# A change to a kernel

A Trainium2 kernel in Tile. Each change is traced through the code before it is run; then its result is given, and at the end why.

## The inputs

From the reference program:

~~~python
D_MODEL = 1024
BATCH = 1
SEQ = 512
DEPTH = 1
GRID_W = 64
CTX_LEN = 256
HEAD_DIM = 64
N_HEADS = 16
N_KV_HEADS = 4
GROUP = N_HEADS // N_KV_HEADS
ATTN_W = N_HEADS * HEAD_DIM
KV_W = N_KV_HEADS * HEAD_DIM
WINDOW = 128
ATTN_BLOCK = 128
ATTN_SCALE = HEAD_DIM ** -0.5
ROPE_BASE = 10000.0
ROPE_PAIRS = HEAD_DIM // 4
POOL_WINDOWS = (2, 4, 8, 16)
N_POOL_GROUPS = len(POOL_WINDOWS)
POOL_W = D_MODEL
POOL_GROUP_W = POOL_W // N_POOL_GROUPS
IN_W = ATTN_W + 2 * KV_W + POOL_W + 2 * D_MODEL
SPLIT_POINTS = (ATTN_W, ATTN_W + KV_W, ATTN_W + 2 * KV_W,
                ATTN_W + 2 * KV_W + POOL_W, ATTN_W + 2 * KV_W + POOL_W + D_MODEL)
N_EXPERTS = 32
TOP_K = 4
D_FF = D_MODEL
SWIGLU_ALPHA = 1.702
SWIGLU_LIMIT = 7.0
EXPERT_BLOCK = 128
NORM_EPS = 1e-5
NEG_INF = -1e30
kernel_name = 'hybrid_dit_gqa_pool_moe_block'
_drawn_inputs = setup_inputs
def setup_inputs(seed: int = 0) -> dict:
    key = jax.random.key(seed)
    ks = jax.random.split(key, 24)
    def nrm(k, shape, scale):
        return jax.random.normal(k, shape, jnp.float32) * scale
    D = D_MODEL
    return {
        'x': nrm(ks[0], (BATCH, SEQ, D), 1.0),
        'c': nrm(ks[1], (BATCH, D), 1.0),
        'ctx': nrm(ks[2], (BATCH, CTX_LEN, D), 1.0),
        'c_ctx': nrm(ks[3], (D,), 1.0),
        'w_ada': nrm(ks[4], (DEPTH, D, 6 * D), 0.5 * D ** -0.5),
        'b_ada': nrm(ks[5], (DEPTH, 6 * D), 0.02),
        'norm1_g': 1.0 + nrm(ks[6], (DEPTH, D), 0.02),
        'norm2_g': 1.0 + nrm(ks[7], (DEPTH, D), 0.02),
        'w_in': nrm(ks[8], (DEPTH, D, IN_W), D ** -0.5),
        'b_in': nrm(ks[9], (DEPTH, IN_W), 0.02),
        'attn_sink': nrm(ks[10], (DEPTH, N_HEADS), 0.5),
        'w_pool': nrm(ks[11], (DEPTH, N_POOL_GROUPS, POOL_GROUP_W, POOL_GROUP_W), POOL_GROUP_W ** -0.5),
        'pool_scale': 1.0 + nrm(ks[12], (DEPTH, POOL_W), 0.02),
        'w_attn_br': nrm(ks[13], (DEPTH, ATTN_W, D), ATTN_W ** -0.5),
        'w_pool_br': nrm(ks[14], (DEPTH, POOL_W, D), POOL_W ** -0.5),
        'w_out': nrm(ks[15], (DEPTH, D, D), D ** -0.5),
        'w_router': nrm(ks[16], (DEPTH, D, N_EXPERTS), D ** -0.5),
        'b_router': nrm(ks[17], (DEPTH, N_EXPERTS), 0.01),
        'w_gu': nrm(ks[18], (DEPTH, N_EXPERTS, D, 2 * D_FF), D ** -0.5),
        'b_gu': nrm(ks[19], (DEPTH, N_EXPERTS, 2 * D_FF), 0.02),
        'w_down': nrm(ks[20], (DEPTH, N_EXPERTS, D_FF, D), D_FF ** -0.5),
        'b_down': nrm(ks[21], (DEPTH, N_EXPERTS, D), 0.02),
        'final_g': 1.0 + nrm(ks[22], (D,), 0.02),
    }
def setup_inputs(seed=0):
    import zlib
    import numpy as np
    out = dict(_drawn_inputs(seed))
    spreads = {}
    factors = {'ctx': 3.335,
     'norm1_g': 8.0,
     'norm2_g': 19.682,
     'b_in': 6.552,
     'attn_sink': 8.0,
     'pool_scale': 7.963,
     'b_router': 48.84,
     'b_gu': 42.091,
     'b_down': 64.0,
     'final_g': 8.326}
    for name, (base, spread) in spreads.items():
        noise = np.random.default_rng([zlib.crc32(name.encode()), seed]).standard_normal(out[name].shape)
        drawn = base * np.exp(spread * noise) if base else spread * noise
        out[name] = __import__('jax').numpy.asarray(drawn.astype(out[name].dtype))
    for name, factor in factors.items():
        out[name] = (out[name] * factor).astype(out[name].dtype)
    return out
~~~

## The kernel

This version passes the check below. Parts that the changes do not touch are left out, as marked.

~~~python
from functools import partial
from contextlib import ExitStack
import numpy as np
import concourse.bass as bass
import concourse.tile as tile
from concourse import mybir
from concourse._compat import with_exitstack
F32 = mybir.dt.float32
F32R = mybir.dt.float32r
BF = mybir.dt.bfloat16
I32 = mybir.dt.int32
U32 = mybir.dt.uint32
AF = mybir.ActivationFunctionType
ALU = mybir.AluOpType
AX = mybir.AxisListType
P = 128
D = 1024
L = 512
LC = 256
KT = D // P
NT = L // P
NTC = LC // P
HD = 64
NKV = 4
GRP = 4
SCALE = HD ** -0.5
EPS = 1e-5
NE = 32
TOPK = 4
CAP = 96
# ... lines 31 to 38 left out
OQ, OK, OV, OU, OGA, OGP = 0, 1024, 1280, 1536, 2560, 3584
# ... lines 40 to 60 left out
def body(ctx, tc, x, c, cx, c_ctx, w_ada, b_ada, norm1_g, norm2_g, w_in, b_in, attn_sink, w_pool,
# ... lines 62 to 70 left out
    w_gu, b_gu, w_down, b_down = w_gu[0], b_gu[0], w_down[0], b_down[0]
    out = out[0]
    cp = ctx.enter_context(tc.tile_pool(name="cp", bufs=1))
    sp = ctx.enter_context(tc.tile_pool(name="sp", bufs=1))
    wk = ctx.enter_context(tc.tile_pool(name="wk", bufs=1))
    ps = ctx.enter_context(tc.tile_pool(name="ps", bufs=1, space=bass.MemoryType.PSUM))
    dp = ctx.enter_context(tc.tile_pool(name="dp", bufs=1, space=bass.MemoryType.DRAM))
    def slot(i, shape, dt, name):
        return sp.tile(shape, dt, tag=f"s{i}", name=name)
    wac = {"i": 0}
    def wa(shape, dt, name, i=None):
# ... lines 82 to 84 left out
        return wk.tile(shape, dt, tag=f"wa{i}", bufs=1, name=name)
    def wb(shape, dt, name):
        return wk.tile(shape, dt, tag="wb", bufs=5, name=name)
    def small(shape, dt, name, bufs=4):
        return wk.tile(shape, dt, tag=f"sm_{name}", bufs=bufs, name=name)
    def ps_s(name):
        return ps.tile([P, 1024], F32, tag="S", bufs=2, name=name)
    def ps_b(tag, name):
        return ps.tile([P, 512], F32, tag=tag, bufs=2 if tag == "PT" else 1, name=name)
    rr = {"i": 0, "tags": ("PT", "PV", "PT", "PJ")}
    def ps_any(name):
        rr["i"] += 1
        return ps_b(rr["tags"][rr["i"] % len(rr["tags"])], name)
    def split(hi, lo, raw, eng="act"):
        if eng == "act":
            act.copy(hi, raw)
        elif eng == "pool":
            pool.tensor_copy(hi, raw)
        else:
            dve.tensor_copy(hi, raw)
        dve.tensor_sub(lo, raw, hi.bitcast(F32))
    def mm3(o, lh, ll, rh, rl, n, last=True, first=True):
        k = 0
        for i in range(n):
            for a, b in ((lh, rh), (ll, rh), (lh, rl)):
                pe.matmul(o, a(i), b(i), start=first and k == 0, stop=last and k == 3 * n - 1)
                k += 1
    jp = cp.tile([P, P], I32, name="jp")
    pool.iota(jp, pattern=[[1, P]], base=0, channel_multiplier=-1)
    ident = cp.tile([P, P], F32, name="ident")
    dve.tensor_scalar(ident, jp, 0.0, None, op0=ALU.is_equal)
    ss = cp.tile([P, 6], F32, name="ss")
# ... lines 117 to 131 stand in the diff
        return lambda k: hx[v][k // 4][:, k % 4, :]
    ring = {"r": 0}
    RD = (9, 10)
    def load_w(src, name):
        raw = slot(RD[ring["r"] % len(RD)], [P, KT, 256], F32, name)
        ring["r"] += 1
        nc.sync.dma_start(raw, src.rearrange("(k p) n -> p k n", p=P))
        return raw
    def hw(shape, dt, name):
        return wk.tile(shape, dt, tag="hw", bufs=4, name=name)
    def halves(raw, m, eng="act"):
        hi = hw([P, KT, P], F32R, "whi")
        lo = hw([P, KT, P], F32R, "wlo")
        split(hi, lo, raw[:, :, m * P:(m + 1) * P], eng)
# ... lines 146 to 154 left out
    ones1 = onesf[0:1, :]
# ... lines 156 to 160 left out
    bv = wk.tile([1, 256], F32, tag="tv", bufs=1, name="bv")
# ... lines 162 to 164 left out
    def roped(pt, off, m, nm, t=None, t2=None):
        if t is None:
            t, t2 = wb([P, L], F32, "rope_t"), wb([P, L], F32, "rope_s")
        act.activation(t, pt, AF.Identity, bias=bcol(off, m), scale=1.0)
# ... lines 169 to 183 left out
    def x_load(i):
        src = x if i < 2 else cx
        r0 = i * 256 if i < 2 else 0
        nc.sync.dma_start(xt[i], src[r0:r0 + 256].rearrange("(t p) n -> p t n", p=P))
    def wada_load(j):
        for part in (1, 0):
            i = (13, 14, 15, "wa", "wa")[(2 * j + 1 - part) % 5]
            raw = wa([P, KT, 256], F32, "wada") if i == "wa" else slot(i, [P, KT, 256], F32, "wada")
            c0 = part * D + j * 256
            nc.sync.dma_start(raw, w_ada[:, c0:c0 + 256].rearrange("(k p) n -> p k n", p=P))
            wad[j, part] = raw
    def norm1(i):
        for j in range(2):
            jk = hw([P, D], F32, "junk")
# ... lines 198 to 202 left out
    def gemv(j):
        raw = wad.pop((j, 1))
# ... lines 205 to 211 left out
        pr = [hw([P, 4, 256], F32, "gemp") for i in range(2)]
        for i in range(2):
            ks = slice(4 * i, 4 * i + 4)
# ... lines 215 to 222 left out
        for part in (1, 0) if j == 0 else (0,):
# ... lines 224 to 233 left out
        mrow, pt, k0 = adt.pop(j), hts[2 * j], 2 * j
# ... lines 235 to 241 left out
        for part in (1, 0):
# ... lines 243 to 251 left out
    def ht(k):
        pt = hts[k] = ps_s("hT")
# ... lines 254 to 256 left out
        pt = hts.pop(k)
# ... lines 258 to 266 left out
    def v_part(j):
        if j == 0:
            vps.extend(ps_b(t, "vps") for t in ("PT", "PT", "PV"))
        for t in range(NT + NTC):
# ... lines 271 to 273 left out
            for k in (2 * j, 2 * j + 1):
                hv = [hxa(v)(k)[:, t * P:(t + 1) * P] if t < NT else hc[v][:, k, (t - NT) * P:(t - NT + 1) * P]
# ... lines 276 to 343 left out
        pt = ps_s("kps")
# ... lines 345 to 367 left out
        pt = ps_b("PJ" if m else "PV", "qps")
# ... lines 369 to 378 left out
    def ada_load(q, s_):
        c0 = 2 * D + q * 256
        raw = slot(s_, [P, KT, 256], F32, "wada2")
# ... lines 382 to 394 left out
    def ada_out(q, raw):
        part, cc = divmod(q, 4)
        o = wb([1, 256], F32, "adab")
        nc.sync.dma_start(o, b_ada[0:1, 2 * D + q * 256:2 * D + (q + 1) * 256])
        pt = ps_b("PT", "adaps")
# ... lines 400 to 402 left out
    def att_scores(S, qs, g, n, h, lo_b, nl):
# ... lines 404 to 406 left out
        for a, b in ((0, min(2, nl)), (2, nl)):
# ... lines 408 to 410 left out
            ks = slice((lo_b + a) * P, (lo_b + b) * P)
# ... lines 412 to 417 left out
    def unit(u):
# ... lines 419 to 421 left out
        return dict(g=g, n=n, lo=lo_b, nl=nl, nk=NTC + nl, W=LC + nl * P,
                    prob=wa([P, GRP, 640], F32, "prob"), den=small([P, GRP], F32, "den"),
                    nm=small([P, GRP], F32, "nm"), es=small([P, GRP], F32, "es"))
# ... lines 425 to 439 left out
    def a_exp(U, h, S):
        hd, W, nmh = GRP * U["g"] + h, U["W"], U["nm"][:, h:h + 1]
        act.activation(U["prob"][:, h, 0:W], S[:, 0:W], AF.Exp, bias=nmh, scale=SCALE,
                       accum_out=U["den"][:, h:h + 1])
# ... lines 444 to 449 left out
        U["ph", j] = wk.tile([P, L], F32R, tag="ph", bufs=3, name="ph")
        act.copy(U["ph", j], U["tp", j])
    def b_lo(U, j):
        pl = wk.tile([P, L], F32R, tag="pl", bufs=3, name="pl")
# ... lines 454 to 459 left out
        vv, ph, pl = U.pop(("pq", j))
# ... lines 461 to 463 left out
        U["tv"] = wk.tile([64, L], F32, tag="tv", bufs=1, name="tv")
        act.copy(U["tv"], U["o"][64:128, :])
    def b_out2(U):
        U["ot"] = wk.tile([P, 2, P], F32, tag="ot", bufs=1, name="ot")
# ... lines 468 to 470 left out
            dve.tensor_add(U["ot"][par * 64:par * 64 + 64], o4[0:64, par], t4[:, par])
# ... lines 472 to 482 left out
    acol = cp.tile([P, 24], F32, name="acol")
# ... lines 484 to 494 left out
            def f():
                z = wb([P, L], F32, "gzt")
                act.activation(z, pt, AF.Identity, bias=bcol(off, m), scale=1.0)
                nc.sync.dma_start(gz[i], z)
# ... lines 499 to 543 left out
        pt = ps_b("PT", "adaps")
# ... lines 545 to 552 left out
        pt = ps_b("PT", "adaT2")
# ... lines 554 to 560 left out
    tiles, srcs = [], []
# ... lines 562 to 588 left out
        def f():
            pool.tensor_sub(lo[:, k], src, hi[:, k].bitcast(F32))
            if part == 1 and m == 1:
                s_load(r + 2)
            wdone[i] = wdone.get(i, 0) + 1
# ... lines 594 to 623 left out
    at = [None] * NKV
# ... lines 625 to 650 left out
        st = stream()
# ... lines 652 to 759 left out
        raw = load_w(w_in[:, OU + g * 256:OU + (g + 1) * 256], "wu_")
        wpr = wk.tile([P, 2, 256], F32, tag="pl", bufs=3, name="wpr")
        nc.sync.dma_start(wpr, w_pool[g].rearrange("(k p) n -> p k n", p=P))
        wph = wk.tile([P, 2, 256], F32R, tag="ph", bufs=3, name="wph")
        wpl = wk.tile([P, 2, 256], F32R, tag="pl", bufs=3, name="wpl")
# ... lines 765 to 794 left out
    g1b, s2b, t2b = rowb[0][:, 0], rowb[0][:, 1], rowb[1][:, 0]
    mg0 = [slot(("17a", "17b")[v], [P, 2, L], F32R, f"mg0{v}") for v in range(2)]
    mg = [slot(18 + i, [P, 2, 2, L], F32R, f"mg{i}") for i in range(2)]
    mgx = [[wk.tile([P, L], F32R, tag=("ph", "pl")[v], bufs=3, name="mgx") for m in range(2)]
           for v in range(2)]
    def mga(k, v):
        if k < 2:
            return mg0[v][:, k, :]
        return mg[k // 2 - 1][:, v, k % 2, :] if k < 6 else mgx[v][k - 6]
# ... lines 804 to 817 left out
    ws, wsh, wor = [None] * 4, [None] * 4, []
# ... lines 819 to 822 left out
        raw = slot(2 + i, [P, KT, 256], F32, "wo")
# ... lines 824 to 831 left out
    raw, braw, sgs = None, br_load(0), br_gate(0)
    adas = {NADA: ada_load(NADA, 2), NADA + 1: ada_load(NADA + 1, 3)}
    for dst, part in ((g1b, 2), (t2b, 3)):
# ... lines 835 to 845 left out
        pt = ps_any("brps")
# ... lines 847 to 871 left out
    if "po" in dbg:
        for g in range(4):
            nc.sync.dma_start(dbg["po"][g], po[g].bitcast(F32))
        for k in range(8):
            for v in range(2):
                nc.sync.dma_start(dbg["mg"][v, :, k, :], mga(k, v).bitcast(F32))
        for i in range(2):
            nc.sync.dma_start(dbg["rowb"][i], rowb[i])
        return
    h2d = dp.tile([L, D], F32, name="h2d")
    acc = dp.tile([L, D], F32, name="acc")
    for j in range(2):
        wo_split(3, j)
# ... lines 885 to 892 stand in the diff
    iota32 = cp.tile([P, NE], F32, name="iota32")
    pool.iota(iota32, pattern=[[1, NE]], base=0, channel_multiplier=0, allow_small_or_imprecise_dtypes=True)
    iota128 = cp.tile([P, P], F32, name="iota128")
    pool.iota(iota128, pattern=[[1, P]], base=1, channel_multiplier=0, allow_small_or_imprecise_dtypes=True)
    pcol = cp.tile([NE, 1], F32, name="pcol")
    pool.iota(pcol, pattern=[[0, 1]], base=0, channel_multiplier=1, allow_small_or_imprecise_dtypes=True)
    tokc = cp.tile([P, NT], F32, name="tokc")
    pool.iota(tokc, pattern=[[P, NT]], base=-int(BIG), channel_multiplier=1,
              allow_small_or_imprecise_dtypes=True)
    lstr = cp.tile([P, P], BF, name="lstr")
    dve.tensor_scalar(lstr, jp, 0.0, None, op0=ALU.is_gt)
    onesb = cp.tile([P, P], BF, name="onesb")
    pool.memset(onesb, 1.0)
    igs = cp.tile([P, NE], I32, name="igs")
    gts = cp.tile([P, NE], F32, name="gts")
    Mb = cp.tile([P, NT, NE], BF, name="Mb")
    G = cp.tile([P, NT, NE], F32, name="G")
    rank1 = cp.tile([P, NT, NE], F32, name="rank1")
    ss4 = cp.tile([P, NT, 4], F32, name="ss4")
    ss2 = cp.tile([P, NT], F32, name="ss2")
    rs2 = cp.tile([P, NT], F32, name="rs2")
    X1, H2, TK = [None] * NT, [None] * NT, [None] * NT
    ht = slot(16, [P, 2, KT, P], F32, "h2T")
    def w_load(t):
        xh = slot(13 + t % 3, [P, 2, D], F32, "xh")
        X1[t], H2[t] = xh[:, 0], xh[:, 1]
        nc.sync.dma_start(X1[t], x[t * P:(t + 1) * P])
# ... lines 920 to 996 stand in the diff
        tmp = wb([P, TOPK, NE], F32, "tabR")
        dve.tensor_mul(tmp, oh4, rank1[:, t, None, :].to_broadcast([P, TOPK, NE]))
# ... lines 999 to 1037 stand in the diff
        i = RS[mr["r"] % len(RS)]
        mr["r"] += 1
        raw = wa([P, 2, D], F32, "mw", 1) if i == "wa1" else slot(i, [P, 2, D], F32, "mw")
        nc.sync.dma_start(raw, src)
        return raw
    def hi_tile():
        mr["h"] += 1
        return slot(HS[(mr["h"] - 1) % len(HS)], [P, 2, D], F32R, "mwh")
    def lo_tile():
        mr["l"] += 1
        return slot(LS[(mr["l"] - 1) % len(LS)], [P, 2, D], F32R, "mwl")
    def msplit(raw):
        hi, lo = hi_tile(), lo_tile()
        split(hi, lo, raw)
        return hi, lo
    selm = cp.tile([P, NE], F32R, name="selm")
    dve.tensor_add(selm, ident[:, 0:NE], ident[:, NE:2 * NE])
    xgb = [hw([P, D], F32, f"xgb{i}") for i in range(2)]
    for i in range(2):
        pool.memset(xgb[i][0:CAP], 0.0)
    g2r = hw([P, D], F32, "g2r")
    nc.sync.dma_start(g2r, bc_row(adad[3], D))
    ltok = cp.tile([P, 1], F32, name="ltok")
    def gather(ig):
        xg = xgb[mr["x"] % 2][0:CAP]
        mr["x"] += 1
        pool.indirect_dma_start(out=xg, out_offset=None, in_=h2d,
                                in_offset=bass.IndirectOffsetOnAxis(ap=ig, axis=0),
                                bounds_check=L - 1, oob_is_err=False)
        return xg
    def dyn_gather(dr, dc):
        oh = wk.tile([P, NT, CAP], F32R, tag="ph", bufs=3, name="oh")
        for t in range(NT):
            pool.tensor_scalar(oh[:, t, :], iota128[:, 0:CAP], dr[:, t:t + 1], None, op0=ALU.is_equal)
        sl = ps_b("PT", "slps")
# ... lines 1073 to 1076 left out
        gt = small([P, 1], F32, "gt")[0:CAP]
# ... lines 1078 to 1080 left out
        pt = ps_b("PT", "trps")
# ... lines 1082 to 1084 left out
    def prep_x(xg, i, xT):
        ks = slice(4 * i, 4 * i + 4)
        trans_split(xg[:, i * L:(i + 1) * L], xT[:, 0, ks, :], xT[:, 1, ks, :])
    def new_xT():
        return wa([P, 2, KT, CAP], F32R, "xT", 0)
    def mm_chunk(os_, lhs, w, first, last, by_half=False):
# ... lines 1091 to 1094 left out
        seen, left = set(), [x[3] for x in seq]
        for k, a, b, j in seq:
            left.remove(j)
            pe.matmul(os_[j], lhs(a, k), b[:, k, j * L:(j + 1) * L], start=first and j not in seen,
                      stop=last and j not in left)
            seen.add(j)
    def scatter(y, iscat):
# ... lines 1102 to 1130 stand in the diff
        if isinstance(e, int):
            return src[e, rows, c0:c0 + D].rearrange("(k p) n -> p k n", p=P)
        return src[bass.ds(e, 1), rows, c0:c0 + D].rearrange("o (k p) n -> p (o k) n", p=P)
    bg = {}
    def bg_load():
        bg["r"] = slot(18, [P, 2 * D], F32, "bgr")
        pool.memset(bg["r"][2 * NE:], 0.0)
        for i in range(2):
            nc.sync.dma_start(bg["r"][i * NE:(i + 1) * NE, :], b_gu)
    def bg_hi():
        bg["h"] = slot(15, [P, 2 * D], F32R, "bgh")
        act.copy(bg["h"], bg["r"])
    def bg_lo():
        hl = slice(NE, 2 * NE)
        dve.tensor_sub(bg["h"][hl], bg["r"][hl], bg["h"][hl].bitcast(F32))
    def sbias(e):
        def f(o, c0):
            pe.matmul(o, selm[:, e:e + 1].to_broadcast([P, CAP]), bg["h"][:, c0:c0 + L], start=False,
                      stop=True)
        return f
    def chunk_mm(st, kind, kk, w):
        first, last = kk == 0, kk == 3
        if kind == "d":
            if first:
                st["dn"] = [ps_b(("PV", "PJ")[q], "dn")[0:CAP] for q in range(2)]
            mm_chunk(st["dn"], lambda a, k: st["aT"][kk // 2][:, a, kk % 2 * 2 + k, :], w, first, last,
                     last and st is ST[-1])
            return
        if first:
            st[kind] = ps_s("gu")[0:CAP, :]
        halves_ = [st[kind][:, j * L:(j + 1) * L] for j in range(2)]
        mm_chunk(halves_, lambda a, k: st["xT"][:, a, 2 * kk + k, :], w, first, False)
        if last:
            for j in range(2):
                st["bias"](halves_[j], (D if kind == "l" else 0) + j * L)
    def f_gm(st):
        gs = slot(13, [P, 2, D], F32, "gs")
# ... lines 1168 to 1185 left out
    def f_y(st, n):
        if n == 0:
            st["y"] = hw([P, D], F32, "y")[0:CAP]
        cs = slice(n * L, (n + 1) * L)
# ... lines 1190 to 1197 left out
    fin = {}
    def fin_load():
        s_ = [RS[i % len(RS)] for i in range(nch - len(RS), nch)]
        fin["free"] = s_[6:]
        fin["y"] = slot(s_[5], [P, 2, D], F32R, "yhl")
        gj = slot(s_[3], [P, 2, D], F32, "fgj")
        fin["g"], fin["j"] = gj[:, 0], gj[:, 1]
        nc.sync.dma_start(fin["g"], bc_row(final_g, D))
        fin["x"] = [wa([P, 2, D], F32, "fx", 1) if i == "wa1" else slot(i, [P, 2, D], F32, "fx")
                    for i in (s_[0], s_[1], s_[2], s_[4])]
    def fx_load():
        for t in range(NT):
            nc.sync.dma_start(fin["x"][t][:, 0], acc[t * P:(t + 1) * P])
    def fin_lo(st, n):
        cs = slice(n * L, (n + 1) * L)
        dve.tensor_sub(fin["y"][0:CAP, 1, cs], st["y"][:, cs], fin["y"][0:CAP, 0, cs].bitcast(F32))
    def fin_add(i, t):
        cs = slice(i * L, (i + 1) * L)
# ... lines 1216 to 1222 stand in the diff
            pool.tensor_mul(xt_[:, 1, cs], xt_[:, 0, cs], fin["g"][:, cs])
    def fin_out():
        xs, ssum = fin["x"], small([P, NT], F32, "fsum", 2)
        dve.reduce_sum(ssum, ss3, axis=AX.X)
        rsqrt(rs3, ssum, NT, "fin")
        for t in (0, 3, 1, 2):
            if t == 3:
                act.activation(xs[t][:, 1], xs[t][:, 1], AF.Copy, scale=rs3[:, t:t + 1])
            else:
                dve.scalar_tensor_tensor(xs[t][:, 1], xs[t][:, 0], rs3[:, t:t + 1], fin["g"], op0=ALU.mult,
                                         op1=ALU.mult)
            nc.sync.dma_start(out[t * P:(t + 1) * P], xs[t][:, 1])
    def fin_rest(first):
        for t in range(2):
            fin_add(0, t)
        if first:
            fin_lo(ST[-1], 1)
# ... lines 1240 to 1244 left out
    ss3 = cp.tile([P, NT, 2], F32, name="ss3")
    rs3 = cp.tile([P, NT], F32, name="rs3")
    def fin_oh():
        it = wk.tile([P, L], F32, tag="pl", bufs=3, name="iota512")
        pool.iota(it, pattern=[[1, L]], base=0, channel_multiplier=0, allow_small_or_imprecise_dtypes=True)
        fin["o"] = wk.tile([P, L], F32R, tag="pl", bufs=3, name="ohT")
# ... lines 1251 to 1257 stand in the diff
            st["xT"] = new_xT()
        prep_x(st["xg"], i, st["xT"])
    lst = cp.tile([P, 2, MAXB], F32, name="lst")
    lsti = cp.tile([1, MAXB + 1], I32, name="lsti")
    lt = {}
    def f_cm():
        lt["p"] = ps_b("PT", "cnt")
        for t in range(NT):
            pe.matmul(lt["p"][0:NE, 0:1], Mb[:, t, :], onesb[:, 0:1], start=t == 0, stop=t == NT - 1)
    def f_cv():
        lw = lt["lw"] = wk.tile([NE, P], F32, tag="ot", bufs=1, name="lw")
        cnt, nb, fl = lw[:, 0:1], lw[:, 1:2], lw[:, 3:3 + NBL]
        dve.tensor_copy(cnt, lt["p"][0:NE, 0:1])
        dve.tensor_scalar(fl, iota32[0:NE, 1:NBL + 1], float(CAP), None, op0=ALU.mult)
        dve.tensor_scalar(fl, fl, cnt, None, op0=ALU.is_lt)
        dve.reduce_sum(nb, fl, axis=AX.X)
# ... lines 1274 to 1279 left out
    def f_sv():
# ... lines 1281 to 1285 left out
        dve.tensor_scalar(d_, iota32[0:NE, 0:MAXB], stt, None, op0=ALU.subtract)
        dve.tensor_scalar(oh_, d_, nb, None, op0=ALU.is_lt)
        dve.scalar_tensor_tensor(oh_, d_, 0.0, oh_, op0=ALU.is_ge, op1=ALU.mult)
        dve.tensor_scalar(lw[:, 64:64 + MAXB], oh_, pcol, None, op0=ALU.mult)
        dve.tensor_scalar(d_, d_, 1.0, float(CAP), op0=ALU.add, op1=ALU.mult)
        dve.tensor_mul(lw[:, 64 + MAXB:64 + 2 * MAXB], d_, oh_)
    def f_lm():
        lt["p"] = ps_b("PT", "lst2")
        pe.matmul(lt["p"][:, 0:2 * MAXB], onesf[0:NE, :], lt["lw"][:, 64:64 + 2 * MAXB], start=True, stop=True)
    def f_lv():
        dve.tensor_copy(lst.rearrange("p a b -> p (a b)"), lt["p"][:, 0:2 * MAXB])
# ... lines 1297 to 1303 stand in the diff
        if e:
            chunks += [(e - 1, "d", kk) for kk in range(4)]
    chunks += [(NE - 1, "d", kk) for kk in range(4)]
    idx = {c: i for i, c in enumerate(chunks)}
    nch = len(chunks)
    raws, spl = {}, {}
    def do_load(c):
        if c < nch:
            raws[c] = mload(chunk_src(*chunks[c]))
    def do_hi(c):
        if c < nch:
            raw = raws.pop(c)
            hi = hi_tile()
            act.copy(hi, raw)
            spl[c] = (hi, raw)
    def do_lo(c, eng=dve):
        if c < nch:
            hi, raw = spl[c]
            lo = lo_tile()
            eng.tensor_sub(lo, raw, hi.bitcast(F32))
            spl[c] = (hi, lo)
    RGE = 12
    due = {}
    def at(c, fn, *a):
        due.setdefault(c, []).append((fn, a))
    for e in range(NE):
        st = ST[e]
        g, l, d = (idx[e, kind, 0] for kind in "gld")
        at(g + 4, f_gm, st), at(g + 4, f_sgm, st), at(g + 5, f_gs, st)
        at(l + 4, f_av, st)
        t0 = idx[e + 1, "g", 0] if e + 1 < NE else l + 4
        at(t0 + 1, f_aT, st, 0), at(t0 + 2, f_aT, st, 1)
        at(d + 4, f_y, st, 0), at(d + 4, f_y, st, 1)
# ... lines 1337 to 1349 stand in the diff
            at(g + 1, f_lm), at(g + 3, f_lv)
        if e == RGE:
            at(g + 1, f_regs)
    at(nch - 6, fin_oh), at(nch - 5, fin_load), at(nch - 2, fx_load)
    LS_ = len(HS) - 1
    with tc.manual_schedule():
        units = [(t, i) for t in range(2) for i in range(4)] + [(t, i) for i in range(2) for t in (2, 3)]
        units += [(t, i) for t in (2, 3) for i in (2, 3)]
        for t in range(3):
# ... lines 1359 to 1452 stand in the diff
            if c < nch:
                e, kind, kk = chunks[c]
                chunk_mm(ST[e], kind, kk, spl.pop(c))
            do_lo(c + LS_)
            do_load(c + LS_ + len(RS))
        fin_rest(True)
        HS, LS, RS = (0, 1), (14, 19), fin["free"]
        mr["r"] = 0
        with tc.For_i(0, lt["n"], 1) as it:
            e = nc.values_load(lsti[0:1, bass.ds(it, 1)], min_val=0, max_val=NE - 1)
            brow = slot(15, [1, 2 * D], F32, "brow")
            nc.sync.dma_start(brow, b_gu[bass.ds(e, 1), :])
            dr = wb([P, NT], F32, "dr")
            thr = wb([P, 1], F32, "thr")
# ... lines 1467 to 1478 left out
            xg, iscat, gt = dyn_gather(dr, dc)
            xT = new_xT()
# ... lines 1481 to 1501 left out
def kernel(**inputs):
# ... lines 1503 to 1508 left out
    for name, a in named:
        arrays[f"in_{name}_dram"] = a
        args.append(nc.dram_tensor(f"in_{name}_dram", a.shape, mybir.dt.from_np(a.dtype),
                                   kind="ExternalInput").ap())
    for i, (shape, dtype) in enumerate(_OUTS):
        dt = mybir.dt.from_np(np.dtype(dtype))
        args.append(nc.dram_tensor(f"out_{i}_dram", shape, dt, kind="ExternalOutput").ap())
# ... lines 1516 to 1519 left out
~~~

## The check

Each version is built for the chip and then run in the instruction-level simulator with its race detector on. The run must end, and the outputs must be finite and agree with the reference within bounds. A version can fail by a data race, a semaphore race, a deadlock, NaN or inf, wrong values, a read of memory that it has not written, or a refusal by the build. The simulator fills memory that was never written with NaN and refuses most reads of bytes that still belong to an earlier tile. Tile gives a tile its slot at its first write; tiles of one tag take their slots in the order in which the code first writes them, while other ready work may be reordered; a deadlock over slots is found when the kernel is built. The race detector takes semaphore waits and drains, with what follows from them, as order. Queue order serves between TensorE's matmuls and transposes, except in the row-tile case below; on another engine it does not order a compute instruction's write after an earlier compute instruction's read, whatever the distance. It also counts as data races, when nothing orders them, two engines on one PSUM bank and 32-partition quadrant, reads included; two matmuls from different row tiles of one tiling mode into one bank and quadrant; and two Pool instructions in which different Q7 cores both read or both write the same 16 partitions, the cores being counted from each operand's start partition. A wait on an engine's compute instruction covers its earlier compute instructions. Most reads of SBUF or PSUM bytes last written under another tensor's name are refused, padding included.

## Change 1, to the kernel above

~~~diff
--- before.py
+++ after.py
@@ -117,15 +117,19 @@
     rs = cp.tile([P, 6], F32, name="rs")
     half = cp.tile([P, 6], F32, name="half")
     pool.memset(half, -0.5)
-    def rsqrt(o, s, n, nm):
+    def rsqrt_a(o, s, n):
         v = small([P, 6], F32, "rv", 2)
-        t = small([P, 6], F32, "rt", 2)
         dve.tensor_scalar(v[:, :n], s, 1.0 / D, EPS, op0=ALU.mult, op1=ALU.add)
         pool.tensor_tensor(o, v[:, :n], half[:, :n], op=ALU.pow)
+        return v
+    def rsqrt_b(o, v, n):
+        t = small([P, 6], F32, "rt", 2)
         dve.tensor_mul(t[:, :n], o, o)
         dve.tensor_mul(t[:, :n], t[:, :n], v[:, :n])
         dve.tensor_scalar(t[:, :n], t[:, :n], -0.5, 1.5, op0=ALU.mult, op1=ALU.add)
         dve.tensor_mul(o, o, t[:, :n])
+    def rsqrt(o, s, n, nm):
+        rsqrt_b(o, rsqrt_a(o, s, n), n)
     hx = [[slot(2 * v + i, [P, 4, L], F32R, f"hx{v}{i}") for i in range(2)] for v in range(2)]
     hc = [slot(4 + v, [P, KT, LC], F32R, f"hc{v}") for v in range(2)]
     def hxa(v):
@@ -885,8 +889,14 @@
     n2row = hw([P, D], F32, "n2row")
     wr = hw([P, KT, NE], F32, "wr")
     nc.sync.dma_start(wr, w_router.rearrange("(k p) e -> p k e", p=P))
-    br = cp.tile([NE, 1], F32, name="br")
-    nc.sync.dma_start(br, b_router.rearrange("o e -> e o"))
+    br = cp.tile([1, NE], F32, name="br")
+    nc.sync.dma_start(br, b_router)
+    lcon = cp.tile([P, NE], F32, name="lcon")
+    pt = ps_any("lcps")
+    for k in range(KT):
+        pe.matmul(pt[:, 0:NE], acol[:, 8 + k:9 + k].to_broadcast([P, P]), wr[:, k, :], start=k == 0, stop=False)
+    pe.matmul(pt[:, 0:NE], ones1, br, start=False, stop=True)
+    act.copy(lcon, pt[:, 0:NE])
     dve.tensor_scalar(s2b, s2b, 1.0, None, op0=ALU.add)
     nc.sync.dma_start(n2row, bc_row(norm2_g[0], D))
     dve.tensor_mul(s2b, s2b, n2row)
@@ -920,77 +930,78 @@
     def n2_s(t, i):
         cs = slice(i * 256, (i + 1) * 256)
         dve.tensor_mul(H2[t][:, cs], X1[t][:, cs], s2b[:, cs])
-    def w_out_q(t, i, late=False):
-        ts, cs = slice(t * P, (t + 1) * P), slice(i * 256, (i + 1) * 256)
+    def w_out_mm(t, i):
+        ts = slice(t * P, (t + 1) * P)
+        pt = ps_any("ops")[:, 0:256]
+        mm3(pt, lambda k: mga(k, 0)[:, ts], lambda k: mga(k, 1)[:, ts],
+            lambda k: wsh[i][:, k, :], lambda k: ws[i][:, k, :], KT)
+        return pt
+    def w_out_v(t, i, pt):
+        cs = slice(i * 256, (i + 1) * 256)
         x1, h2 = X1[t], H2[t]
-        pt = ps_any("ops")
-        mm3(pt[:, 0:256], lambda k: mga(k, 0)[:, ts], lambda k: mga(k, 1)[:, ts],
-            lambda k: wsh[i][:, k, :], lambda k: ws[i][:, k, :], KT)
-        dve.tensor_mul(h2[:, cs], pt[:, 0:256], g1b[:, cs])
+        dve.tensor_mul(h2[:, cs], pt, g1b[:, cs])
         dve.tensor_add(x1[:, cs], x1[:, cs], h2[:, cs])
-        jk = wb([P, 256], F32, "jk")
+        jk = wk.tile([P, 256], F32, tag="tv", bufs=1, name="jk")
         act.activation(jk, x1[:, cs], AF.Square, accum_out=ss4[:, t, i:i + 1])
-        if not late:
-            n2_s(t, i)
-    def n2_r(t):
+        dve.tensor_mul(h2[:, cs], x1[:, cs], s2b[:, cs])
+    def n2_ra(t):
         dve.reduce_sum(ss2[:, t:t + 1], ss4[:, t, :], axis=AX.X)
-        rsqrt(rs2[:, t:t + 1], ss2[:, t:t + 1], 1, f"n2_{t}")
-    def n2_h(t):
-        h2 = H2[t]
-        for i in range(2):
-            cs = slice(i * L, (i + 1) * L)
-            dve.scalar_tensor_tensor(h2[:, cs], h2[:, cs], rs2[:, t:t + 1], t2b[:, cs], op0=ALU.mult,
-                                     op1=ALU.add)
+        TK[t] = rsqrt_a(rs2[:, t:t + 1], ss2[:, t:t + 1], 1)
+    def n2_rb(t):
+        rsqrt_b(rs2[:, t:t + 1], TK[t], 1)
+    def n2_h(t, i):
+        h2, cs = H2[t], slice(i * L, (i + 1) * L)
+        dve.scalar_tensor_tensor(h2[:, cs], h2[:, cs], rs2[:, t:t + 1], t2b[:, cs], op0=ALU.mult,
+                                 op1=ALU.add)
     def h2_out(t):
-        nc.sync.dma_start(h2d[t * P:(t + 1) * P], H2[t])
+        pool.dma_start(h2d[t * P:(t + 1) * P], H2[t])
     def acc_out(t):
-        nc.sync.dma_start(acc[t * P:(t + 1) * P], X1[t])
-    def h2tr(t):
-        h2, hv = H2[t], ht[:, t % 2]
-        for i in range(2):
-            pt = ps_s("h2ps")[:, 0:L]
-            for k in range(4):
-                pe.transpose(pt[:, k * P:(k + 1) * P], h2[:, (4 * i + k) * P:(4 * i + k + 1) * P], ident)
-            act.copy(hv[:, 4 * i:4 * i + 4, :].rearrange("p k t -> p (k t)"), pt)
-    def lgt(t):
-        hv = ht[:, t % 2]
-        pl_ = ps_any("lgps")
-        for k in range(KT):
-            pe.matmul(pl_[0:NE, 0:P], wr[:, k, :], hv[:, k, :], start=k == 0, stop=k == KT - 1)
-        lt_ = wk.tile([NE, P], F32, tag="ot", bufs=1, name="lgT")
-        act.activation(lt_, pl_[0:NE, 0:P], AF.Identity, bias=br, scale=1.0)
-        TK[t] = pl_, lt_
-    def lgt_t(t):
-        pl_, lt_ = TK[t]
-        pe.transpose(pl_[:, P:P + NE], lt_, ident[0:NE, 0:NE])
-        lg = pl_[:, P:P + NE]
+        pool.dma_start(acc[t * P:(t + 1) * P], X1[t])
+    rps = {}
+    def rmm(o, a, b, stop):
+        pe.matmul(o, a, b, start="on" not in rps, stop=stop)
+        rps["on"] = 1
+    def h2tr(t, i):
+        pt = ps_any("h2ps")[:, 0:256]
+        for k in range(2):
+            pe.transpose(pt[:, k * P:(k + 1) * P], H2[t][:, (2 * i + k) * P:(2 * i + k + 1) * P], ident)
+        act.copy(ht[:, t % 2, 2 * i:2 * i + 2, :].rearrange("p k t -> p (k t)"), pt)
+    def lgt(t, i):
+        if "b" not in rps:
+            rps["b"] = ps_b("PJ", "router")
+            rr["tags"] = ("PT", "PV", "PT")
+        for k in (2 * i, 2 * i + 1):
+            rmm(rps["b"][:, t * NE:(t + 1) * NE], ht[:, t % 2, k, :], wr[:, k, :], k == KT - 1)
+    def lg_fin(t):
+        lg = small([P, NE], F32, "lg", 2)
+        dve.scalar_tensor_tensor(lg, rps["b"][:, t * NE:(t + 1) * NE], rs2[:, t:t + 1], lcon, op0=ALU.mult,
+                                 op1=ALU.add)
         if "lg" in dbg:
             nc.sync.dma_start(dbg["lg"][t * P:(t + 1) * P], lg)
         TK[t] = lg
-    def topk(*ts):
-        a, b, n = ts[0], ts[-1] + 1, len(ts)
-        v8 = small([P, 2, 8], F32, "v8", 2)[:, 0:n]
-        i8 = small([P, 2, 8], U32, "i8", 2)[:, 0:n]
-        for k, t in enumerate(ts):
-            dve.max(v8[:, k], TK[t])
-            dve.max_index(i8[:, k], v8[:, k], TK[t])
-        nv = small([P, 2], F32, "nv", 2)[:, 0:n]
-        dve.tensor_scalar(nv, v8[:, :, 0], -1.0, None, op0=ALU.mult)
-        ex = small([P, 2, TOPK], F32, "ex", 2)[:, 0:n]
-        sm = small([P, 2], F32, "sm", 2)[:, 0:n]
-        for k in range(n):
-            act.activation(ex[:, k], v8[:, k, 0:TOPK], AF.Exp, bias=nv[:, k:k + 1], scale=1.0,
-                           accum_out=sm[:, k:k + 1])
-        oh4 = wb([P, 2, TOPK, NE], F32, "oh4")[:, 0:n]
-        for k in range(n):
-            dve.tensor_tensor(oh4[:, k], iota32[:, None, :].to_broadcast([P, TOPK, NE]),
-                              i8[:, k, 0:TOPK, None].to_broadcast([P, TOPK, NE]), op=ALU.is_equal)
+    def topk(t):
+        lg = TK[t]
+        v8 = small([P, 8], F32, "v8", 2)
+        i8 = small([P, 8], U32, "i8", 2)
+        dve.max(v8, lg)
+        dve.max_index(i8, v8, lg)
+        oh4 = wb([P, TOPK, NE], F32, "oh4")
+        dve.tensor_tensor(oh4, iota32[:, None, :].to_broadcast([P, TOPK, NE]),
+                          i8[:, 0:TOPK, None].to_broadcast([P, TOPK, NE]), op=ALU.is_equal)
         with nc.allow_low_precision(reason="sums of zeros and ones up to 4 are exact in bfloat16"):
-            dve.reduce_sum(Mb[:, a:b, :], oh4.rearrange("p t j e -> p t e j"), axis=AX.X)
-        TK[a] = (a, b, n, sm, ex, oh4)
+            dve.reduce_sum(Mb[:, t, :], oh4.rearrange("p j e -> p e j"), axis=AX.X)
+        TK[t] = v8, oh4
+    def topw(t):
+        v8, oh4 = TK[t]
+        nv = small([P, 1], F32, "nv", 2)
+        dve.tensor_scalar(nv, v8[:, 0:1], -1.0, None, op0=ALU.mult)
+        ex = small([P, TOPK], F32, "ex", 2)
+        sm = small([P, 1], F32, "sm", 2)
+        act.activation(ex, v8[:, 0:TOPK], AF.Exp, bias=nv, scale=1.0, accum_out=sm)
+        TK[t] = sm, ex, oh4
     tab = {}
-    def tab_rank(t, eng):
-        oh4 = TK[t][5][:, 0]
+    def tab_rank(t):
+        oh4 = TK[t][2]
         bt = tab["b", t] = wb([P, TOPK, 3, NE], F32R, "tabB")
         dve.tensor_scalar(bt[:, :, 0, :], oh4, tokc[:, t:t + 1], None, op0=ALU.mult)
         rj = small([P, TOPK], F32, "rj", 2)
@@ -999,39 +1010,50 @@
         dve.reduce_sum(rj, tmp, axis=AX.X)
         at_ = tab["a", t] = wb([P, TOPK, CAP], F32R, "tabA")
         for j in range(TOPK):
-            eng.tensor_scalar(at_[:, j, :], iota128[:, 0:CAP], rj[:, j:j + 1], None, op0=ALU.is_equal)
+            dve.tensor_scalar(at_[:, j, :], iota128[:, 0:CAP], rj[:, j:j + 1], None, op0=ALU.is_equal)
     def gates(t):
-        a, b, n, sm, ex, oh4 = TK[t]
+        sm, ex, oh4 = TK[t]
         dve.reciprocal(sm, sm)
-        dve.tensor_mul(ex, ex, sm[:, :, None].to_broadcast([P, n, TOPK]))
-        dve.tensor_mul(oh4, oh4, ex[:, :, :, None].to_broadcast([P, n, TOPK, NE]))
+        dve.tensor_scalar(ex, ex, sm, None, op0=ALU.mult)
+        dve.tensor_mul(oh4, oh4, ex[:, :, None].to_broadcast([P, TOPK, NE]))
         bt = tab["b", t]
-        dve.tensor_copy(bt[:, :, 1, :], oh4[:, 0])
-        dve.tensor_sub(bt[:, :, 2, :], oh4[:, 0], bt[:, :, 1, :].bitcast(F32))
-    def gates_g(t):
-        a, b, n, sm, ex, oh4 = TK[t]
-        dve.reduce_sum(G[:, a:b, :], oh4.rearrange("p t j e -> p t e j"), axis=AX.X)
+        dve.tensor_copy(bt[:, :, 1, :], oh4)
+        dve.tensor_sub(bt[:, :, 2, :], oh4, bt[:, :, 1, :].bitcast(F32))
+        dve.reduce_sum(G[:, t, :], oh4.rearrange("p j e -> p e j"), axis=AX.X)
+    TAB = 2 * NT * NE
     def tab_mm(t):
-        if t == 0:
-            rr["tags"] = ("PT", "PV", "PT")
-            tab["ps"] = ps_b("PJ", "tabps")
         for j in range(TOPK):
-            pe.matmul(tab["ps"][0:CAP, 0:3 * NE], tab["a", t][:, j, :],
-                      tab["b", t][:, j].rearrange("p c e -> p (c e)"),
-                      start=t == 0 and j == 0, stop=t == NT - 1 and j == TOPK - 1)
+            rmm(rps["b"][0:CAP, TAB:TAB + 3 * NE], tab["a", t][:, j, :],
+                tab["b", t][:, j].rearrange("p c e -> p (c e)"), t == NT - 1 and j == TOPK - 1)
     def tab_out():
-        o = tab["ps"][0:CAP, 0:3 * NE].rearrange("p (c e) -> p c e", c=3)
+        o = rps["b"][0:CAP, TAB:TAB + 3 * NE].rearrange("p (c e) -> p c e", c=3)
         dve.tensor_scalar(igs[0:CAP], o[:, 0, :], BIG, None, op0=ALU.add)
-    def tab_gt():
-        o = tab["ps"][0:CAP, 0:3 * NE].rearrange("p (c e) -> p c e", c=3)
         dve.reduce_sum(gts[0:CAP], o[:, 1:3, :].rearrange("p c e -> p e c"), axis=AX.X)
         dve.tensor_scalar(ltok[0:CAP], o[:, 0, NE - 1:NE], BIG, None, op0=ALU.add)
-    def rnk(t):
-        pr = ps_any("rkps")
+    def rnk_mm(t):
+        pr = rps["b"][:, (NT + t) * NE:(NT + t + 1) * NE]
         for tt in range(t):
-            pe.matmul(pr[:, 0:NE], onesb, Mb[:, tt, :], start=tt == 0, stop=False)
-        pe.matmul(pr[:, 0:NE], lstr, Mb[:, t, :], start=t == 0, stop=True)
-        dve.scalar_tensor_tensor(rank1[:, t, :], pr[:, 0:NE], 1.0, Mb[:, t, :], op0=ALU.add, op1=ALU.mult)
+            rmm(pr, onesb, Mb[:, tt, :], False)
+        rmm(pr, lstr, Mb[:, t, :], True)
+    def rnk_v(t):
+        dve.scalar_tensor_tensor(rank1[:, t, :], rps["b"][:, (NT + t) * NE:(NT + t + 1) * NE], 1.0, Mb[:, t, :],
+                                 op0=ALU.add, op1=ALU.mult)
+        if "oh" not in rps:
+            rps["oh"] = wk.tile([P, 2, CAP], F32, tag="ph", bufs=3, name="oh0")
+        dve.tensor_scalar(rps["oh"][:, t % 2], iota128[:, 0:CAP], rank1[:, t, 0:1], None, op0=ALU.is_equal)
+    def x0_mm(t):
+        if t == 0:
+            rps["x"] = ps_s("x0")
+        for k in range(KT):
+            c = k // 4 * L + k % 4 * CAP
+            pe.matmul(rps["x"][:, c:c + CAP], H2[t][:, k * P:(k + 1) * P], rps["oh"][:, t % 2],
+                      start=t == 0 and k % 4 == 0, stop=t == NT - 1)
+    def x0_out():
+        xT = ST[0]["xT"] = new_xT()
+        for i in range(2):
+            ks = slice(4 * i, 4 * i + 4)
+            split(xT[:, 0, ks, :], xT[:, 1, ks, :],
+                  rps["x"][:, i * L:i * L + 4 * CAP].rearrange("p (k s) -> p k s", k=4))
     RS, HS, LS = (9, 10, 4, 5, 6, 3, 2, "wa1"), (7, 0, 1, 18), (14, 19, 16)
     mr = {"r": 0, "h": 0, "l": 0, "x": 0}
     def mload(src):
@@ -1102,29 +1124,29 @@
         pool.indirect_dma_start(out=acc, out_offset=bass.IndirectOffsetOnAxis(ap=iscat, axis=0),
                                 in_=y, in_offset=None, bounds_check=L - 1, oob_is_err=False,
                                 compute_op=ALU.add)
-    bdn = []
-    idt = cp.tile([P, NT], I32, name="idt")
-    pool.iota(idt, pattern=[[P, NT]], base=0, channel_multiplier=1)
     abt = {}
     def f_gT():
-        for i in range(2):
-            bdn.append(wk.tile([NE, L], F32, tag="pl", bufs=3, name="bdn"))
-            nc.sync.dma_start(bdn[i], b_down[:, i * L:(i + 1) * L])
-        abt["gT"] = wk.tile([NE, L], F32, tag="pl", bufs=3, name="gT")
+        g = abt["g"] = hw([P, NT, 3, NE], F32R, "gs3")
+        dve.tensor_copy(g[:, :, 0, :], G)
+        dve.tensor_sub(g[:, :, 1, :], G, g[:, :, 0, :].bitcast(F32))
+        dve.tensor_copy(g[:, :, 2, :], g[:, :, 0, :].bitcast(F32))
+    def f_gTt():
         pt = ps_b("PT", "gTps")
         for t in range(NT):
-            pe.transpose(pt[0:NE, t * P:(t + 1) * P], G[:, t, :], ident)
-        act.copy(abt["gT"], pt[0:NE, :])
-    def f_abm(t, i):
-        pt = ps_b("PT", "abps")
-        pe.matmul(pt, abt["gT"][:, t * P:(t + 1) * P], bdn[i], start=True, stop=True)
-        abt["ps"] = pt
-    def f_abv(t, i):
-        if i == 0:
-            abt["y"] = hw([P, D], F32, "y")
-        dve.tensor_mul(abt["y"][:, i * L:(i + 1) * L], abt["ps"], g2r[:, i * L:(i + 1) * L])
-        if i:
-            scatter(abt["y"], idt[:, t:t + 1])
+            pe.transpose(pt[0:3 * NE, t * P:(t + 1) * P],
+                         abt["g"][:, t].rearrange("p c e -> p (c e)").bitcast(F32), ident)
+        abt["gT"] = wk.tile([3 * NE, L], F32R, tag="pl", bufs=3, name="gT")
+        act.copy(abt["gT"], pt[0:3 * NE, :])
+    def f_bd(i):
+        raw = abt["raw", i] = wk.tile([3 * NE, L], F32, tag="pl", bufs=3, name="bdr")
+        for c in range(3):
+            nc.sync.dma_start(raw[c * NE:(c + 1) * NE], b_down[:, i * L:(i + 1) * L])
+    def f_bdv(i):
+        raw = abt["raw", i]
+        b3 = abt["b", i] = wk.tile([3 * NE, L], F32R, tag="ph", bufs=3, name="bd3")
+        dve.tensor_mul(raw, raw, g2r[0:3 * NE, i * L:(i + 1) * L])
+        dve.tensor_copy(b3, raw)
+        dve.tensor_sub(b3[2 * NE:], raw[2 * NE:], b3[2 * NE:].bitcast(F32))
     def chunk_src(e, kind, kk):
         src, c0 = (w_down, 0) if kind == "d" else (w_gu, D if kind == "l" else 0)
         rows = slice(kk * 256, (kk + 1) * 256)
@@ -1216,7 +1238,8 @@
         pt = ps_s("fin")[:, 0:L] if t % 2 else ps_b("PT", "fin")
         xt_ = fin["x"][t]
         for v in range(2):
-            pe.matmul(pt, fin["o"][0:CAP, t * P:(t + 1) * P], fin["y"][0:CAP, v, cs], start=v == 0, stop=v == 1)
+            pe.matmul(pt, fin["o"][0:CAP, t * P:(t + 1) * P], fin["y"][0:CAP, v, cs], start=v == 0, stop=False)
+        pe.matmul(pt, abt["gT"][:, t * P:(t + 1) * P], abt["b", i], start=False, stop=True)
         dve.tensor_add(xt_[:, 0, cs], xt_[:, 0, cs], pt)
         act.activation(fin["j"][:, cs], xt_[:, 0, cs], AF.Square, accum_out=ss3[:, t, i:i + 1])
         if t == 3:
@@ -1251,7 +1274,6 @@
         dve.tensor_scalar(fin["o"][0:CAP], it[0:CAP], ltok[0:CAP], None, op0=ALU.is_equal)
     def f_gather(e):
         st = ST[e]
-        st["iscat"], st["gt"] = igs[0:CAP, e:e + 1], gts[0:CAP, e:e + 1]
         st["xg"] = gather(st["iscat"])
     def f_x(st, i):
         if i == 0:
@@ -1297,7 +1319,7 @@
         dve.tensor_copy(lsti[:, 0:MAXB], lt["p"][0:1, 0:MAXB])
     def f_regs():
         lt["n"] = nc.values_load(lsti[0:1, MAXB:MAXB + 1], min_val=0, max_val=MAXB)
-    ST = [dict(bias=sbias(e)) for e in range(NE)]
+    ST = [dict(bias=sbias(e), iscat=igs[0:CAP, e:e + 1], gt=gts[0:CAP, e:e + 1]) for e in range(NE)]
     chunks = []
     for e in range(NE):
         chunks += [(e, kind, kk) for kind in "gl" for kk in range(4)]
@@ -1337,13 +1359,12 @@
         if e + 1 < NE:
             x0 = idx[e - 1, "d", 0] if e else l + 4
             at(x0 + (1 if e else 0), f_x, ST[e + 1], 0), at(x0 + (2 if e else 0), f_x, ST[e + 1], 1)
-        if e + 2 < NE:
+        if e and e + 2 < NE:
             at(g + 3, f_gather, e + 2)
-        if e == 1:
-            at(g + 1, f_gT)
-        if 2 <= e < 2 + NT:
-            at(g + 1, f_abm, e - 2, 0), at(g + 3, f_abv, e - 2, 0)
-            at(l + 1, f_abm, e - 2, 1), at(l + 3, f_abv, e - 2, 1)
+        if e in (2, 4):
+            at(g + 1, f_bd, e // 2 - 1), at(l + 3, f_bdv, e // 2 - 1)
+        if e == 6:
+            at(g + 1, f_gT), at(l + 1, f_gTt)
         if e == 8:
             at(g + 1, f_cm), at(g + 3, f_cv), at(l + 1, f_sm), at(l + 3, f_sv)
         if e == 9:
@@ -1359,94 +1380,82 @@
             w_load(t)
         for c in range(2):
             do_load(c)
+        after = {
+            3: [(n2_ra, 0), (n2_rb, 0), (n2_h, 0, 0), (n2_h, 0, 1), (acc_out, 0), (h2_out, 0)],
+            5: [(lg_fin, 0), (topk, 0), (topw, 0)],
+            6: [(rnk_mm, 0), (rnk_v, 0), (tab_rank, 0)],
+            7: [(x0_mm, 0), (n2_ra, 1), (gates, 0), (n2_rb, 1), (n2_h, 1, 0), (n2_h, 1, 1), (acc_out, 1),
+                (h2_out, 1), (w_load, 3)],
+            8: [(tab_mm, 0)],
+            9: [(lg_fin, 1), (topk, 1), (topw, 1), (do_load, 2), (do_load, 3)],
+            10: [(rnk_mm, 1), (rnk_v, 1), (tab_rank, 1)],
+            11: [(x0_mm, 1), (gates, 1), (do_load, 4), (do_hi, 0)],
+            12: [(tab_mm, 1), (do_lo, 0)],
+            13: [(n2_ra, 2), (n2_rb, 2)],
+        }
         for q, (t, i) in enumerate(units):
-            w_out_q(t, i, q >= 14)
-            if q in (3, 7):
-                n2_r(t)
-                n2_h(t)
-                acc_out(t)
-                h2_out(t)
-            if q == 5:
-                h2tr(0)
-            if q == 7:
-                lgt(0)
-                w_load(3)
-            if q == 8:
-                lgt_t(0)
-                topk(0)
-            if q == 9:
-                h2tr(1)
-                do_load(2)
-                do_load(3)
-            if q == 10:
-                rnk(0)
-                tab_rank(0, pool)
-                gates(0)
-                gates_g(0)
-            if q == 11:
-                lgt(1)
-                do_load(4)
-                do_hi(0)
-                do_lo(0, pool)
-            if q == 12:
-                lgt_t(1)
-                topk(1)
-            if q == 13:
-                rnk(1)
-                n2_r(2)
-                tab_rank(1, pool)
-                gates(1)
-                gates_g(1)
+            pt = w_out_mm(t, i)
             if q == 14:
-                n2_h(2)
-                do_load(5)
-                do_load(6)
-        acc_out(2)
-        h2_out(2)
-        h2tr(2)
-        n2_r(3)
-        n2_s(3, 2)
-        n2_s(3, 3)
-        n2_h(3)
-        h2_out(3)
+                h2tr(*units[13])
+            w_out_v(t, i, pt)
+            if 1 <= q <= 13:
+                h2tr(*units[q - 1])
+            if q >= 2:
+                lgt(*units[q - 2])
+            if q == 14:
+                lgt(*units[13])
+                lg_fin(2)
+                topk(2)
+                n2_h(2, 0)
+                n2_h(2, 1)
+            for f, *a in after.get(q, []):
+                f(*a)
+        n2_ra(3)
+        rnk_mm(2)
+        rnk_v(2)
+        h2tr(*units[14])
+        lgt(*units[14])
+        h2tr(*units[15])
+        lgt(*units[15])
+        do_load(5)
+        do_load(6)
         bg_load()
+        n2_rb(3)
+        lg_fin(3)
+        topk(3)
+        do_hi(1)
+        x0_mm(2)
+        n2_h(3, 0)
+        rnk_mm(3)
+        rnk_v(3)
+        n2_h(3, 1)
+        x0_mm(3)
+        for t in (2, 3):
+            acc_out(t)
+            h2_out(t)
         do_load(7)
         do_load(8)
-        do_hi(1)
-        do_lo(1, pool)
-        tab_mm(0)
-        tab_mm(1)
-        lgt(2)
-        h2tr(3)
-        lgt_t(2)
-        topk(2)
-        lgt(3)
-        rnk(2)
-        tab_rank(2, pool)
+        topw(2)
+        topw(3)
+        do_hi(2)
+        tab_rank(2)
+        x0_out()
+        do_lo(1)
         gates(2)
-        lgt_t(3)
-        topk(3)
-        do_hi(2)
-        rnk(3)
+        tab_rank(3)
+        do_load(9)
+        bg_hi()
+        do_lo(2)
+        gates(3)
         tab_mm(2)
-        tab_rank(3, dve)
-        gates(3)
-        tab_mm(3)
-        tab_out()
-        f_gather(0)
-        f_gather(1)
-        do_load(9)
-        acc_out(3)
-        bg_hi()
-        tab_gt()
-        do_lo(2)
-        gates_g(2)
-        gates_g(3)
-        for i in range(2):
-            f_x(ST[0], i)
-        bg_lo()
         do_load(10)
         for c in range(nch + 1):
+            if c == 1:
+                tab_mm(3)
+                tab_out()
+                f_gather(1)
+                f_gather(2)
+                bg_lo()
             do_hi(c + LS_)
             for fn, a in due.pop(c, []):
                 fn(*a)
~~~

### Trace

1. Hunks in order.
 - `rsqrt` is split into `rsqrt_a` (tag `sm_rv`) and `rsqrt_b` (`sm_rt`).
 - `br` becomes [1, 32]. New `lcon` [128, 32] comes from `acol[:, 8:16]`, `wr`, `ones1`, `br` through one `ps_any` bank.
 - `w_out_q` splits into `w_out_mm` and `w_out_v`; `jk` moves to tag `tv`.
 - `h2_out` and `acc_out` move to the Pool queue.
 - `h2tr` and `lgt` work per 256 columns; logits, ranks and table share one `PJ` bank, `rps["b"]`.
 - `topk` works per tile and `topw` is split off. `rnk` is split and builds `oh0` (tag `ph`). `x0_mm` and `x0_out` build `ST[0]["xT"]` by way of a tag `S` tile.
 - The bias of the down projection moves from `f_abm`/`f_abv` scatters to `f_gT`, `f_gTt`, `f_bd`, `f_bdv` and a third matmul in `fin_add`.
 - `iscat` and `gt` move into `ST`. The schedule is rewritten with the dict `after`.

2. `rsqrt` split. `rsqrt_a` returns `v`, and `n2_ra` stores it in `TK[t]`. For t=0, `n2_rb` reads it in the same list, before `lg_fin` replaces `TK[0]`. For t=1, `gates(0)` stands between and touches only `TK[0]`. For t=3, `n2_ra(3)` precedes `n2_rb(3)`, and `lg_fin(3)` follows. `rv` has two slots and at most one live v. Closed.

3. `lcon`. Eight fp32 matmuls with K=128, M=128, N=32 follow one start, then K=1 from `ones1` and `br` closes the group. Output is 128 partitions by 32 columns, copied by ScalarE. Its meaning needs `acol` columns 8 to 15 to hold shift2, the same vector as `t2b`. The lines that fill `acol` are left out, so this is not decided here. The algebra intended is logits = rs·(x1·s2)@wr + t2@wr + b, which requires the transposed operand to be x1·s2 without rs and without t2.

4. Shared bank `rps["b"]`. Columns: logits 0 to 127, ranks 128 to 255, table from `TAB` = 2·4·32 = 256 to 351, under 512. `rmm` sets start once, on the first `lgt`, whose output covers 128 partitions, hence all four quadrants. The Trainium skill's PSUM page says a start clears bits over the whole bank in the quadrants written, and a later write without start overwrites where the bit is clear. Each later region is disjoint in columns, so on the chip, by that page, its first matmul overwrites and the rest add. The table has 96 partitions, three whole quadrants. Reads by VectorE alternate with TensorE writes in the same bank; Tile orders same-bank pairs of two engines within a tensor.

5. Release of PJ. Is there a cycle with `dn`? The first "d" chunk is index 16, since chunks are g0, l0, g1, l1, d0. `tab_out` is written at c == 1, so the PJ tile is last read long before. `ps_any` drops PJ from its tags at the first `lgt`, before it would want it again. At q=14 the `w_out_mm` bank is still held while `h2tr` takes another: the next tag is either different or the second PT slot. Closed.

6. `x0_mm`. Columns are k//4·512 + (k%4)·96, at most 384 used in each bank. Start falls at t=0, k=0 and k=4, one per bank. `rps["oh"]` compares `iota128` (base 1) with `rank1[:, t, 0:1]`, which is 0 for tokens not chosen, so no false match. It reads `H2[t]`, which must hold the normalised rows: at q=7 for t=0 (`n2_h` at q=3), q=11 for t=1 (`n2_h` at q=7). Correct for this reader. `w_load(3)` takes slot 13 after `x0_mm(0)` in code order. One S tile is held until `x0_out`, written before the first `gu`.

7. `H2` has another reader, `h2tr`, which needs the rows before normalisation. Which comes first? `w_out_v` writes `h2[:, cs] = x1*s2b`. `n2_h` overwrites in place:
`dve.scalar_tensor_tensor(h2[:, cs], h2[:, cs], rs2[:, t:t + 1], t2b[:, cs], ...)`.
The loop runs `if 1 <= q <= 13: h2tr(*units[q - 1])`. Trips by hand:
 - q=1: `h2tr(0, 0)`, columns 0 to 255, raw.
 - q=3: `w_out_v(0, 3)`, `h2tr(0, 2)`, columns 512 to 767, raw; then `after[3]` runs `n2_ra(0)`, `n2_rb(0)`, `n2_h(0, 0)`, `n2_h(0, 1)`. All 1024 columns are now h·rs + t2.
 - q=4: `h2tr(*units[3])` = `h2tr(0, 3)`, transposing columns (6 and 7)·128, that is 768 to 1023, after they were overwritten.

8. Does anything restore the raw values, or does the scheduler move the transpose ahead? Tile's dependence is read after write in the order of the code, so the transpose waits for `n2_h(0, 1)`. It is deterministic and no race. `lgt(0, 3)` at q=5 then multiplies these columns by `wr`, and `lg_fin(0)` applies `rs2` again and adds the whole `lcon`. The last quarter therefore contributes rs·(rs·h + t2)·w instead of rs·h·w.

9. Same for t=1: `after[7]` runs `n2_h(1, 0)` and `n2_h(1, 1)`, while `h2tr(1, 3)` = `units[7]` comes at q=8. For t=2, `units[13]` = (2, 3) is transposed at q=14 before `n2_h(2, ...)`, correct. For t=3, `h2tr(*units[15])` precedes `n2_h(3, 0)`, correct. So 256 of 512 tokens get wrong logits.

10. Is the error large enough? `norm2_g` is scaled by 19.682, so normalised entries are about 20 in size, and a quarter of 1024 terms with weights of 1/32 gives a logit part of about 10. Multiplying that part once too often by rs, with x1 = x plus a gated branch fed by `norm1_g` scaled by 8, changes logits by units unless rs is almost exactly 1 for every token. The doubled t2 part is wrong even then. Top-4 choices and softmax weights among 32 experts change, and expert outputs carry `b_down` scaled by 64. This exceeds any reasonable tolerance. Values stay finite: there is no division by zero, and slots are filled by the wrong but valid choices.

11. Remaining places. The wb tag, 5 slots: before `tab_rank(3)` the live tiles are `oh4` of 2 and 3, `tabB` and `tabA` of 2; `gates(2)` is written before and frees one, so `tabB`, `tmp` and then `tabA` fit with a free-pool allocator. `gT` rows: hi, lo, hi of G against `bd3` rows: hi, hi, lo (`b3[2 * NE:]`, start partition 64), giving the three split products. `raw` is multiplied by `g2r` and all 96 rows are loaded. `fin_add` has `start=v == 0`, then stop on the third. The tag `pl` holds `gT`, `iota512` and `ohT` at the end, three of three. In `ph` the two `bd3` tiles stay live beside at most one other. `f_gather(0)` is gone, and `ST[0]` has `xT` from `x0_out`; `iscat` and `gt` are views of `igs` and `gts`, written in `tab_out` before `f_gather(1)`. No earlier stop is found.

12. Weighing. The overwrite of columns 768 to 1023 before their transpose, for tiles 0 and 1, holds on every schedule and gives finite wrong logits. The hidden fill of `acol` and slot pressure are only possible troubles. The forecast is an ended run whose output differs from the reference.

Verdict before the run: it gives wrong values (chance of passing: 4 in 100).

### Result

The version deadlocked.

~~~text
DeadlockException: Deadlock detected!
Tile mwh_5828 (needed by I-5829, InstTensorCopy from kernel.py::1339) is waiting for a slot of tag 's18' of pool 'sp' (bufs=1); all of that tag's slots are held by bgr_5711.
Tile mw_5845 (needed by I-5846, InstDMACopy from kernel.py::1063) is waiting for a slot of tag 's5' of pool 'sp' (bufs=1); all of that tag's slots are held by mw_5411.
If the tiles on a line above must be live at the same time, raise bufs= for their tag or give some of them another tag.
  line 1525, in kernel: with tile.TileContext(nc) as tc:
~~~

## Why change 1 failed

Another version passed the same check. Against the failing version (the hunks that bear on the fault; 4 others are left out):

~~~diff
--- before.py
+++ after.py
@@ -1072,8 +1072,8 @@
         hi, lo = hi_tile(), lo_tile()
         split(hi, lo, raw)
         return hi, lo
-    selm = cp.tile([P, NE], F32R, name="selm")
-    dve.tensor_add(selm, ident[:, 0:NE], ident[:, NE:2 * NE])
+    selm = cp.tile([P, 2 * NE], F32R, name="selm")
+    dve.tensor_add(selm, ident[:, 0:2 * NE], ident[:, 2 * NE:])
     xgb = [hw([P, D], F32, f"xgb{i}") for i in range(2)]
     for i in range(2):
         pool.memset(xgb[i][0:CAP], 0.0)
@@ -1155,20 +1155,22 @@
         return src[bass.ds(e, 1), rows, c0:c0 + D].rearrange("o (k p) n -> p (o k) n", p=P)
     bg = {}
     def bg_load():
-        bg["r"] = slot(18, [P, 2 * D], F32, "bgr")
-        pool.memset(bg["r"][2 * NE:], 0.0)
-        for i in range(2):
-            nc.sync.dma_start(bg["r"][i * NE:(i + 1) * NE, :], b_gu)
+        bg["r"] = hw([P, D], F32, "bgr")
+        for v in range(2):
+            for part in range(2):
+                r0 = (2 * v + part) * NE
+                nc.sync.dma_start(bg["r"][r0:r0 + NE, :], b_gu[:, part * D:(part + 1) * D])
     def bg_hi():
-        bg["h"] = slot(15, [P, 2 * D], F32R, "bgh")
+        bg["h"] = slot(15, [P, D], F32R, "bgh")
         act.copy(bg["h"], bg["r"])
     def bg_lo():
-        hl = slice(NE, 2 * NE)
+        hl = slice(2 * NE, 4 * NE)
         dve.tensor_sub(bg["h"][hl], bg["r"][hl], bg["h"][hl].bitcast(F32))
     def sbias(e):
         def f(o, c0):
-            pe.matmul(o, selm[:, e:e + 1].to_broadcast([P, CAP]), bg["h"][:, c0:c0 + L], start=False,
-                      stop=True)
+            part, c1 = divmod(c0, D)
+            pe.matmul(o, selm[:, part * NE + e:part * NE + e + 1].to_broadcast([P, CAP]), bg["h"][:, c1:c1 + L],
+                      start=False, stop=True)
         return f
     def chunk_mm(st, kind, kk, w):
         first, last = kk == 0, kk == 3
@@ -1381,12 +1383,12 @@
         for c in range(2):
             do_load(c)
         after = {
-            3: [(n2_ra, 0), (n2_rb, 0), (n2_h, 0, 0), (n2_h, 0, 1), (acc_out, 0), (h2_out, 0)],
+            3: [(n2_ra, 0), (n2_rb, 0)],
+            4: [(n2_h, 0, 0), (n2_h, 0, 1), (acc_out, 0), (h2_out, 0)],
             5: [(lg_fin, 0), (topk, 0), (topw, 0)],
             6: [(rnk_mm, 0), (rnk_v, 0), (tab_rank, 0)],
-            7: [(x0_mm, 0), (n2_ra, 1), (gates, 0), (n2_rb, 1), (n2_h, 1, 0), (n2_h, 1, 1), (acc_out, 1),
-                (h2_out, 1), (w_load, 3)],
-            8: [(tab_mm, 0)],
+            7: [(x0_mm, 0), (n2_ra, 1), (gates, 0), (n2_rb, 1), (w_load, 3)],
+            8: [(tab_mm, 0), (n2_h, 1, 0), (n2_h, 1, 1), (acc_out, 1), (h2_out, 1)],
             9: [(lg_fin, 1), (topk, 1), (topw, 1), (do_load, 2), (do_load, 3)],
             10: [(rnk_mm, 1), (rnk_v, 1), (tab_rank, 1)],
             11: [(x0_mm, 1), (gates, 1), (do_load, 4), (do_hi, 0)],
@@ -1444,7 +1446,6 @@
         gates(2)
         tab_rank(3)
         do_load(9)
-        bg_hi()
         do_lo(2)
         gates(3)
         tab_mm(2)
@@ -1455,6 +1456,8 @@
                 tab_out()
                 f_gather(1)
                 f_gather(2)
+                bg_hi()
+            if c == 2:
                 bg_lo()
             do_hi(c + LS_)
             for fn, a in due.pop(c, []):
~~~

`bg_load` puts `bgr` in slot 18, and `bg_lo` is its last reader. Change 1 moved `bg_lo()` from before the chunk loop to its c == 1 trip.

Slot 18 is also the fourth entry of `HS = (7, 0, 1, 18)`. With `LS_ = len(HS) - 1` = 3, the c = 0 trip writes `do_hi(3)`, the fourth `hi_tile()`, which needs slot 18. That is the TensorCopy of `mwh_5828` waiting on `bgr_5711`.

Later in the c = 0 trip `do_lo(3)` runs `eng.tensor_sub(lo, raw, hi.bitcast(F32))` on VectorE and needs that hi. `bg_lo` stands behind it on the same engine under `tc.manual_schedule()`. So the hi waits for `bg_lo`, `bg_lo` for `do_lo(3)`, and `do_lo(3)` for the hi.

The second line follows. Load 3 holds `RS[3]` = slot 5 until chunk 3 is split, and `do_load(0 + 3 + 8)` = load 11 wants that slot.

By the check's statement a tile takes its slot at its first write, and the message shows `bgr_5711` still holding slot 18. Tile releases a slot only after every access to its tile, here after `bg_lo`.

The repair takes `bgr` out of slot 18, `bg["r"] = hw([P, D], F32, "bgr")`, with `selm` widened for the folded layout. That cures the cycle: `bg_lo` is even later there, at c == 2. The earlier kernel kept slot 18 and was protected by `bg_lo()` before the loop.

On a chip. The build stops while the instructions are being ordered, so no program exists and nothing reaches a chip.

The trace in hindsight. No step visited `bg_lo()`. Step 1 hid its move under "The schedule is rewritten", and step 11 closed with "No earlier stop is found" after counting only `wb`, `pl` and `ph`. Step 5 looked at the PSUM tags alone. It was assumed that a reader may move past c = 0 without meeting the rotation of the `sp` slots. The printed `slot(18, ...)`, `HS`, `LS_` and the loop's `do_hi(c + LS_)` give chunk 3 in slot 18 at c = 0, one trip before `bg_lo`.

The fault of steps 7 to 9 stands in the code: `n2_h(0, ...)` and `n2_h(1, ...)` precede the transposes of their last quarters. It was ranked first though a build deadlock comes before any value; its effect is not run. The passing version does not have it: `after[4]` and `after[8]` hold those `n2_h` calls, behind `h2tr` of the last quarter in the same trip.

To carry over. When a tile's last reader moves into a loop that rotates tiles through fixed slots, compute which trip first reuses that tile's slot, and check that the reader stands before it and not behind an instruction that waits for the new tile.
